# A change to a kernel

A Trainium2 kernel in raw Bass. Each change is traced through the code before it is run; then its result is given, and at the end why.

## The inputs

From the reference program:

~~~python
D_MODEL = 1024
BATCH = 1
SEQ = 1024
DEPTH = 1
DEC_BATCH = 8
DEC_SEQ = 1
PAST_LEN = 8192
PAGE_SIZE = 128
HEAD_DIM = 64
N_Q_HEADS = 8
N_KV_HEADS = 2
Q_PER_KV = N_Q_HEADS // N_KV_HEADS
ATTN_WIDTH = N_Q_HEADS * HEAD_DIM
KV_WIDTH = N_KV_HEADS * HEAD_DIM
WINDOW = 128
ROPE_THETA = 10000.0
GMLP_WIDTH = D_MODEL - ATTN_WIDTH
GMLP_GROUPS = 8
GMLP_GROUP_DIM = GMLP_WIDTH // GMLP_GROUPS
CHUNK = 128
MIX_WIDTH = ATTN_WIDTH + GMLP_WIDTH
Q_END = ATTN_WIDTH
K_END = Q_END + KV_WIDTH
V_END = K_END + KV_WIDTH
U_END = V_END + GMLP_WIDTH
IN_PROJ_WIDTH = U_END + GMLP_WIDTH
N_GROUPS = 4
EXPERTS_PER_GROUP = 8
N_EXPERTS = N_GROUPS * EXPERTS_PER_GROUP
TOP_K = 2
D_EXPERT = 256
EPS = 1e-6
NEG_INF = -1e30
kernel_name = "hymba_swa_sink_gmlp_hier_moe_step"
_drawn_inputs = setup_inputs
def setup_inputs(seed: int = 0) -> dict:
    key = jax.random.key(seed)
    ks = jax.random.split(key, 24)
    f32 = jnp.float32
    nrm = lambda k, shp, sc: jax.random.normal(k, shp, f32) * sc
    return {
        "x_prompt": nrm(ks[0], (BATCH, SEQ, D_MODEL), 1.0),
        "x_sample": nrm(ks[1], (DEC_BATCH, DEC_SEQ, D_MODEL), 1.0),
        "cache_swa_k": nrm(ks[2], (DEPTH, DEC_BATCH, WINDOW, N_KV_HEADS, HEAD_DIM), 1.0),
        "cache_swa_v": nrm(ks[3], (DEPTH, DEC_BATCH, WINDOW, N_KV_HEADS, HEAD_DIM), 1.0),
        "norm_mix_g": 1.0 + nrm(ks[4], (DEPTH, D_MODEL), 0.02),
        "w_in": nrm(ks[5], (DEPTH, D_MODEL, IN_PROJ_WIDTH), D_MODEL ** -0.5),
        "attn_sinks": nrm(ks[6], (DEPTH, N_Q_HEADS), 0.5),
        "gmlp_ln_g": 1.0 + nrm(ks[7], (DEPTH, GMLP_WIDTH), 0.02),
        "gmlp_ln_b": nrm(ks[8], (DEPTH, GMLP_WIDTH), 0.02),
        "gmlp_w_s": nrm(ks[9], (DEPTH, GMLP_GROUPS, CHUNK, CHUNK), CHUNK ** -0.5),
        "gmlp_b_s": 1.0 + nrm(ks[10], (DEPTH, GMLP_GROUPS, CHUNK), 0.1),
        "w_out": nrm(ks[11], (DEPTH, MIX_WIDTH, D_MODEL), MIX_WIDTH ** -0.5),
        "norm_ffn_g": 1.0 + nrm(ks[12], (DEPTH, D_MODEL), 0.02),
        "router_group_w": nrm(ks[13], (DEPTH, D_MODEL, N_GROUPS), D_MODEL ** -0.5),
        "router_group_b": nrm(ks[14], (DEPTH, N_GROUPS), 0.01),
        "router_expert_w": nrm(ks[15], (DEPTH, D_MODEL, N_GROUPS, EXPERTS_PER_GROUP), D_MODEL ** -0.5),
        "router_expert_b": nrm(ks[16], (DEPTH, N_GROUPS, EXPERTS_PER_GROUP), 0.01),
        "expert_w_gate": nrm(ks[17], (DEPTH, N_EXPERTS, D_MODEL, D_EXPERT), D_MODEL ** -0.5),
        "expert_w_up": nrm(ks[18], (DEPTH, N_EXPERTS, D_MODEL, D_EXPERT), D_MODEL ** -0.5),
        "expert_w_down": nrm(ks[19], (DEPTH, N_EXPERTS, D_EXPERT, D_MODEL), D_EXPERT ** -0.5),
        "final_norm_g": 1.0 + nrm(ks[20], (D_MODEL,), 0.02),
    }
def setup_inputs(seed=0):
    import zlib
    import numpy as np
    out = dict(_drawn_inputs(seed))
    spreads = {}
    factors = {'attn_sinks': 8.0,
     'gmlp_ln_g': 7.819,
     'gmlp_ln_b': 8.267,
     'router_group_b': 12.631,
     'router_expert_b': 3.974,
     'final_norm_g': 8.738,
     'norm_ffn_g': 2.668}
    for name, (base, spread) in spreads.items():
        noise = np.random.default_rng([zlib.crc32(name.encode()), seed]).standard_normal(out[name].shape)
        drawn = base * np.exp(spread * noise) if base else spread * noise
        out[name] = __import__('jax').numpy.asarray(drawn.astype(out[name].dtype))
    for name, factor in factors.items():
        out[name] = (out[name] * factor).astype(out[name].dtype)
    return out
~~~

## The kernel

This version passes the check below. Parts that the changes do not touch are left out, as marked.

~~~python
from contextlib import ExitStack
import concourse.bass as bass
from concourse import mybir
F32 = mybir.dt.float32
F32R = mybir.dt.float32r
BF16 = mybir.dt.bfloat16
I32 = mybir.dt.int32
U32 = mybir.dt.uint32
ALU = mybir.AluOpType
ACT = mybir.ActivationFunctionType
AX = mybir.AxisListType.X
P = 128
D = 1024
DC = D // P
N_PROMPT = 1024
N_SAMPLE = 8
N_TOK = N_PROMPT + N_SAMPLE
T_P = N_PROMPT // P
T = T_P + 1
HD = 64
# ... lines 21 to 28 left out
NGRP = 4
EPG = 8
NE = 32
# ... lines 32 to 39 left out
T_A = T - 3
# ... lines 41 to 59 left out
class Region:
    def __init__(self, nc, base, start, end):
        self.nc, self.base, self.at, self.end = nc, base, start, end
    def take(self, name, shape, dt):
        n = 1
        for s in shape[1:]:
            n *= s
        size = -(-n * (2 if dt == BF16 else 4) // 32) * 32
        got = self.nc.alloc_sbuf_tensor_at(name, shape, dt, offset=self.base + self.at)
        self.at += size
        assert self.at <= self.end, (name, self.at, self.end)
        return got
# ... lines 72 to 78 left out
def build(nc, x_rows, cache_k, cache_v, mix_g, w_in, sinks_b, sink_rows, ln_g, ln_b, w_s, b_sT, b_s, w_out, ffn_g,
# ... lines 80 to 84 left out
    y_d = nc.dram_tensor("y_d", [2 * T * P, D], F32).ap()
    ctx = ExitStack()
    with ctx:
# ... lines 88 to 91 left out
        psT = [bank("psT0"), bank("psT1")]
        psZ = [bank("psZ0"), bank("psZ1")]
        psS = bank("psS", 2)
        psO = bank("psO")
        psG = bank("psG")
        base = 16512
# ... lines 98 to 102 left out
        small = r3.take("small", [P, 64], F32)
# ... lines 104 to 142 left out
        csr = r3.take("csr", [P, HD], F32)
# ... lines 144 to 146 left out
        sinkr = r3.take("sinkr", [P, 1], F32)
        w00 = r3.take("w00", [P, NG], F32)
        b00 = r3.take("b00", [P, NG], F32)
        w_r = r3.take("w_r", [P, DC, HD], F32)
        b_rt = r3.take("b_rt", [P, NGRP + NE], F32)
# ... lines 152 to 157 stand in the diff
        ic_src = r_ic.take("ic_src", [P, 4], I32)
        ic_dst = r_ic.take("ic_dst", [P, 4], I32)
        r_s = Region(nc, base, r2.at, 147456)
        xs_t = Region(nc, base, r_s.at, r_s.at + 4 * D).take("xs_t", [N_SAMPLE, D], F32)
        vc_t = r_s.take("vc_t", [P, N_SAMPLE, P], F32)
# ... lines 163 to 172 left out
        for n, at in enumerate([0, 49152]):
            q1 = Region(nc, base, at, at + 32 * D)
# ... lines 175 to 188 left out
        x1b = s2.take("x1b", [P, D], F32)
        at4 = s2.at
        h_t = s2.take("h_t", [P, D], F32)
        hT = s2.take("hT", [P, DC, P], F32)
        at4_end = at3 = s_at
        at3_end = s_at + 16384
        junk2 = Region(nc, base, at3, at3 + 2 * D).take("junk2", [P, D], BF16)
        ffg = Region(nc, base, at3_end, at3_end + 4 * D).take("ffg", [P, D], F32)
# ... lines 197 to 205 left out
        tmp_e = s3b.take("tmp_e", [P, T, NE], F32)
        g8 = [s3b.take(f"g8_{n}", [P, T, EPG], F32) for n in range(6)]
# ... lines 208 to 220 left out
        for n, at in enumerate([90112, 65536, 0, 24576]):
# ... lines 222 to 259 left out
        def x1(t):
            if isinstance(t, int) and t == T_P:
                return x1b[:]
            return x1a[:, t, :] if isinstance(t, int) else x1a[:, bass.ds(t, 1), :].squeeze(1)
# ... lines 264 to 312 left out
        s_gmo = sem("s_gmo")
# ... lines 314 to 329 left out
        s_op = sem("s_op")
        s_x1 = sem("s_x1")
        s_sq2 = sem("s_sq2")
        s_r2 = sem("s_r2")
        s_fg2 = sem("s_fg2")
        s_h = sem("s_h")
        s_hst = sem("s_hst")
        s_hTp = sem("s_hTp")
        s_hTa = sem("s_hTa")
        s_hTv = sem("s_hTv")
        s_lg = sem("s_lg")
        s_lgo = sem("s_lgo")
        s_rv = sem("s_rv")
        s_ra = sem("s_ra")
        s_rp = sem("s_rp")
        s_idx = sem("s_idx")
        s_tc = sem("s_tc")
        s_wg = [sem(f"s_wg{n}") for n in range(4)]
        s_wd = [sem(f"s_wd{n}") for n in range(4)]
# ... lines 349 to 416 left out
        def _(sp):
# ... lines 418 to 422 left out
            def load_wo(n):
                if n < N_WO // 2:
                    for k in range(NKV):
                        sp.dma_start(wo_raw(n)[k * HD:(k + 1) * HD], wo_att[k][:, 2 * n:2 * n + 2, :]).then_inc(s_wo[n], 16)
# ... lines 427 to 433 left out
            sp.dma_start(cst[:, C_CS + HD:], consts[:, C_CS + HD:]).then_inc(s_small, 16)
            sp.dma_start(ws_raw[:], w_s.rearrange("g t s -> t g s")).then_inc(s_ws, 16)
            sp.dma_start(kc_t[:], cache_k.rearrange("b s n -> s b n")).then_inc(s_ws, 16)
            sp.dma_start(sink_t[:], sinks_b.to_broadcast([P, NQ])).then_inc(s_small, 16)
            sp.dma_start(lng[:], ln_g.to_broadcast([P, GW])).then_inc(s_small, 16)
            sp.dma_start(lnb[:], ln_b.to_broadcast([P, GW])).then_inc(s_small, 16)
# ... lines 440 to 444 left out
            with nc.allow_non_contiguous_dma(reason="eight elements"):
                sp.dma_start(w00[0:N_SAMPLE, :], w_s[:, 0:1, 0:1].rearrange("g a b -> (a b) g")
                             .to_broadcast([N_SAMPLE, NG])).then_inc(s_small, 16)
                sp.dma_start(b00[0:N_SAMPLE, :], b_sT[0:1, :].to_broadcast([N_SAMPLE, NG])).then_inc(s_small, 16)
            def stage1(t):
# ... lines 450 to 459 left out
                if not (isinstance(t, int) and t == 0):
                    sp.wait_ge(s_att, t)
                    sp.wait_ge(s_gmo, t)
# ... lines 463 to 472 left out
            sp.dma_start(w_r[:, :, 0:NGRP], w_rg.rearrange("(c p) n -> p c n", p=P)).then_inc(s_p2, 16)
            sp.dma_start(w_r[:, :, NGRP:NGRP + NE], w_re.rearrange("(c p) n -> p c n", p=P)).then_inc(s_p2, 16)
            with nc.allow_non_contiguous_dma(reason="one column of gains for each chunk"):
                sp.dma_start(ffgT[:], ffn_g.rearrange("o (c p) -> p (o c)", p=P)).then_inc(s_p2, 16)
            sp.dma_start(b_rt[:], b_r.to_broadcast([P, NGRP + NE])).then_inc(s_p2, 16)
# ... lines 478 to 488 left out
            def load_x1(t):
                sp.dma_start(x1(t), rows(x_rows, t)).then_inc(s_xr[t % 2], 16)
# ... lines 491 to 503 left out
            sp.wait_ge(s_gmo, T_P - 1)
# ... lines 505 to 512 left out
            sp.dma_start(ffg[:], ffn_g.to_broadcast([P, D])).then_inc(s_p2, 16)
            def load_gate_up(i, g, k, done):
                for j, w in enumerate((w_gate, w_up)):
                    at = g * EPG + i
                    src = w[at] if isinstance(at, int) else w[bass.ds(at, 1)].squeeze(0)
                    sp.dma_start(wg[k][:, j], src.rearrange("(p c) f -> p c f", c=DC)).then_inc(done, 16)
            def load_down(i, g, k, done):
                at = g * EPG + i
                src = w_down[at] if isinstance(at, int) else w_down[bass.ds(at, 1)].squeeze(0)
                sp.dma_start(wd[k][:], src.rearrange("(c p) n -> p c n", p=P)).then_inc(done, 16)
            def load_expert(k):
                load_gate_up(0, k, k, s_wg[k])
                load_down(0, k, k, s_wd[k])
# ... lines 526 to 528 left out
            def stage2(t):
                if 0 < t < T_P:
                    sp.wait_ge(s_op, 2 * t)
                    sp.wait_ge(s_mix, 16 * (t + 2))
                    load_m(t + 1)
                if t < T_P:
# ... lines 535 to 545 left out
                    if t > 0:
                        sp.wait_ge(s_x1, 2 * t - 1)
# ... lines 548 to 550 left out
                if t == 2:
                    sp.wait_ge(s_att, T_P)
                    sp.wait_ge(s_gmo, T_P)
# ... lines 554 to 559 left out
                    sp.dma_start(g_sample, vn_t[0:N_SAMPLE, :]).then_inc(s_kvout, 16)
                    load_expert(0)
                elif t == 6:
                    sp.dma_start(rows(mix_d, T_P), mix_t[:]).then_inc(s_mix, 16)
            for t in range(T):
                stage2(t)
# ... lines 566 to 573 stand in the diff
                load_gate_up(i, k, k, s_wg[k])
                sp.wait_ge(s_dn, i * NGRP + (k - 3))
                load_down(i, k, k, s_wd[k])
            with sp.Fori(1, EPG) as i:
                for k in range(NGRP):
                    stage4(i, k)
            def load_y(i, buf, k, done):
                t, n = final_tile(i)
                src = y_d.rearrange("(r k) n -> r k n", k=2)[:, k]
                sp.dma_start(buf[0:n], rows(src, t, n)).then_inc(done, 16)
            for b in range(2):
                sp.wait_ge(s_sc4[b], (NE - NGRP) // 2 * 16)
# ... lines 586 to 590 left out
            sp.dma_start(fing[:], fin_g.to_broadcast([P, D])).then_inc(s_gain, 16)
# ... lines 592 to 594 left out
            with sp.If(most > SLOTS):
                with sp.Fori(0, N_CHUNK - 1) as m:
                    with sp.Fori(0, EPG) as i:
                        for g in range(NGRP):
                            sp.wait_ge(o_ic, m * NE + i * NGRP + (g + 1))
# ... lines 600 to 607 left out
            for i in range(T + 1):
# ... lines 609 to 611 left out
                if i > 0:
                    t, n = final_tile(i - 1)
                    sp.wait_ge(s_fo, i)
                    sp.dma_start(rows(y_rows, t, n), x1(t)[0:n]).then_inc(s_out, 16)
# ... lines 616 to 618 left out
        def _(pe):
# ... lines 620 to 623 left out
            def set_up():
                pe.wait_ge(s_wmask, 1)
                for b in range(2):
# ... lines 627 to 629 left out
                    transposes(lambda j: ws_raw[:, 4 * b + j, :], 4, psT[b]).then_inc(s_tset, 1)
                pe.wait_ge(s_ws, 32)
                for b in range(2):
                    pe.wait_ge(s_eset_a if b == 0 else s_eset_v, 1)
                    transposes(lambda j: kc_t[:, 4 * b + j, :], 4, psT[b]).then_inc(s_tset, 1)
            def t_x(t):
                pe.wait_ge(s_x, 16 * (t + 1))
                for b in range(2):
# ... lines 638 to 641 left out
                    transposes(lambda j: x_t[:, (4 * b + j) * P:(4 * b + j + 1) * P], 4, psT[b]).then_inc(s_xTp, 1)
# ... lines 643 to 684 left out
            def t_qk(t):
                pe.wait_ge(s_qr, t + 1)
                if not (isinstance(t, int) and t == 0):
                    pe.wait_ge(s_gmo, t)
                transposes(lambda j: q_ro[:, j * P:(j + 1) * P], 4, psG).then_inc(s_qkTp, 1)
# ... lines 690 to 692 left out
                transposes(lambda j: k_ro[:], 1, psS).then_inc(s_qkTp, 1)
            def t_qk_sample():
                pe.wait_ge(s_qr, T)
                pe.wait_ge(s_sm, 2 * T_P)
                transposes(lambda j: q_ro[:, j * P:(j + 1) * P], 4, psS[:, 512:1024]).then_inc(s_qkTp, 1)
                pe.wait_ge(s_kr, T)
                transposes(lambda j: k_ro[:], 1, psS).then_inc(s_qkTp, 1)
# ... lines 700 to 714 left out
            def t_p(t, g):
                pe.wait_ge(s_pn, 2 * t + g + 1)
                for b in range(2):
                    if g == 1:
                        pe.wait_ge(s_pTa if b == 0 else s_pTv, 2 * t + 1)
                    if keys(t):
                        transposes(lambda j: s_t[g][:, 2 * b + j, P:2 * P], 2, psT[b]).then_inc(s_pTp, 1)
# ... lines 722 to 749 left out
            def t_u(t):
                pe.wait_ge(s_u, t + 1)
                pe.wait_ge(s_gma, t + 1)
                transposes(lambda j: u_t[:, j * P:(j + 1) * P], 4, psG).then_inc(s_uTp, 1)
# ... lines 754 to 801 left out
            def sample_rows():
                pe.wait_ge(s_sv, 2)
                pe.wait_ge(s_att, T_P)
                nc.tensor.matmul(psO[0:64, 128:129], prod[:], small[:, 0:1], start=True, stop=True).then_inc(s_sp, 1)
                nc.tensor.transpose(psO[0:64, 0:P], sT_s[:].rearrange("p g r -> p (g r)"), ident).then_inc(s_sp, 1)
            def sample_weights():
                pe.wait_ge(s_sv, 6)
                nc.tensor.transpose(psS[:, 0:64], s_s[:, 0:P], ident[0:64, 0:64]).then_inc(s_sp, 1)
# ... lines 810 to 822 left out
            def sample_out():
                pe.wait_ge(s_sgm, 1)
                for j in range(NG // 2):
                    last = nc.tensor.transpose(psS[:, 512 + j * N_SAMPLE:512 + (j + 1) * N_SAMPLE],
                                               vg_t[0:N_SAMPLE, j * P:(j + 1) * P], ident[0:N_SAMPLE, 0:N_SAMPLE])
                last.then_inc(s_sp, 1)
            def out_chunks(t, h, chunks):
                b = t % 2
                for c in chunks:
                    for n, (a, w) in enumerate(((mT_hi, wo_hi), (mT_lo, wo_hi), (mT_hi, wo_lo))):
                        last = nc.tensor.matmul(psZ[h][:], a[b][:, c, :], w[c // 4][:, c % 4, h * 512:(h + 1) * 512],
                                                start=(c == 0 and n == 0), stop=(c == DC - 1 and n == 2))
                return last
            def out_half(t, h):
                if h == 0:
                    pe.wait_ge(s_mh, t + 1)
                    pe.wait_ge(s_mlo, t + 1)
                pe.wait_ge(s_x1, 2 * t - 1 + h)
                if (t, h) == (2, 1):
# ... lines 842 to 847 stand in the diff
                    out_chunks(t, h, range(2, DC)).then_inc(s_op, 1)
                elif (t, h) in ((3, 1), (5, 1)):
                    for c in range(DC):
                        last = out_chunks(t, h, (c,))
                        (sample_scores if t == 3 else sample_values)(c)
                    last.then_inc(s_op, 1)
                else:
                    out_chunks(t, h, range(DC)).then_inc(s_op, 1)
            def out_first(n):
# ... lines 857 to 861 left out
                for h in range(2):
                    if n == 0:
                        pe.wait_ge(s_u if h == 0 else s_vg, T_P)
                    last = out_chunks(0, h, (2 * n, 2 * n + 1))
                    if n == N_WO - 1:
                        last.then_inc(s_op, 1)
            def t_h(t):
                pe.wait_ge(s_x1, 2 * t + 2)
                if t == 0:
                    pe.wait_ge(s_pTa, 2 * T_P)
                    pe.wait_ge(s_pTv, 2 * T_P)
                else:
                    pe.wait_ge(s_hTa, t)
                    pe.wait_ge(s_hTv, t)
# ... lines 876 to 890 stand in the diff
                                                start=(c < 2), stop=(c >= DC - 2), skip_group_check=True)
# ... lines 892 to 898 stand in the diff
                pe.wait_ge(s_hTv, T_P)
                for j in range(DC):
                    last = nc.tensor.transpose(psT[0][:, j * N_SAMPLE:(j + 1) * N_SAMPLE],
                                               x1b[0:N_SAMPLE, j * P:(j + 1) * P], ident[0:N_SAMPLE, 0:N_SAMPLE])
# ... lines 903 to 911 stand in the diff
                pe.wait_ge(s_lgo, 2 * t + 1)
                nc.tensor.matmul(psG[:, P:P + NGRP + NE], lgT[:], both[:], start=True, stop=True, skip_group_check=True)\
                    .then_inc(s_lg, 1)
            def stage2(t):
                out_half(t, 0)
                if t == 1:
                    t_p(T_P - 1, 1)
                elif t == 2:
                    route(0)
                    t_qk_sample()
                    t_h(1)
                else:
                    t_h(t - 1)
                out_half(t, 1)
                if t == 5:
                    sample_out()
# ... lines 928 to 933 stand in the diff
                    sample_rows()
                elif t == 4:
                    sample_weights()
            out_first(0)
            out_first(1)
# ... lines 939 to 948 left out
            def ranks(bank_, a, b):
                mm(bank_[:, 0:(b - a) * NE], tr_bf[:], m_bf[:, a:b, :].rearrange("p t e -> p (t e)"), start=(a == 0), stop=False)
                for j in range(a, b - 1):
                    last = mm(bank_[:, (j + 1 - a) * NE:(b - a) * NE].rearrange("p (t e) -> p t e", e=NE), on_bf[:],
                              m_bf[:, j:j + 1, :].to_broadcast([P, b - 1 - j, NE]), start=False, stop=(j == b - 2))
                return last
            def counts(bank_, a, b, first, n):
                for j in range(a, b):
                    k = 0 if first else j + 1 - a
                    last = mm(bank_[:, k * NE:n * NE].rearrange("p (t e) -> p t e", e=NE), on_bf[:],
# ... lines 959 to 970 stand in the diff
            def table_part(bank_, a, b, first, last_):
                for k in range(2):
                    for t in range(a, b):
                        last = mm(bank_[:, 0:3 * NE], oh_r[:, k, t, :], rhs_t[:, k, t, :],
                                  start=(first and t == a and k == 0), stop=(last_ and t == b - 1 and k == 1))
                return last
            pe.wait_ge(s_rv, 3)
            table_part(psZ[0], 0, T_A, True, False)
            keep_busy(20)
            pe.wait_ge(s_rv, 4)
            mm(psO[:, 0:(T - T_A) * NE], tr_bf[:], m_bf[:, T_A:T, :].rearrange("p t e -> p (t e)"), start=False, stop=False)
            counts(psO, T_A, T, False, T - T_A + 1).then_inc(s_rp, 1)
            pe.wait_ge(s_rv, 6)
            pe.wait_ge(s_tc, 1)
            table_part(psZ[0], T_A, T, False, True).then_inc(s_rp, 1)
            keep_busy(18)
            def table(ready, before, done):
# ... lines 988 to 992 left out
                last.then_inc(done, 1)
            def t_g(slot, done):
                for k in range(2):
                    transposes(lambda j: xg[slot][:, (4 * k + j) * P:(4 * k + j + 1) * P], 4, psT[k]).then_inc(done, 1)
            def gate_up(z, w, done):
                for c in range(DC):
                    last = nc.tensor.matmul(psZ[z][:], xgT[:, c, :], w[:, :, c, :], start=(c == 0), stop=(c == DC - 1))
                last.then_inc(done, 1)
# ... lines 1001 to 1014 left out
            def t_hid(done):
                transposes(lambda j: hid[:, j * P:(j + 1) * P], 2, psO).then_inc(done, 1)
            def down(w, done):
# ... lines 1018 to 1021 left out
                last.then_inc(done, 1)
# ... lines 1023 to 1028 left out
            def down_split(k, done, halves=(0, 1)):
# ... lines 1030 to 1036 left out
                if halves[-1] == 1:
                    last.then_inc(done, 1)
# ... lines 1039 to 1052 left out
            def stage4(e, k):
# ... lines 1054 to 1056 left out
                pe.wait_ge(s_wg[k], (e - k + 4) * 8)
# ... lines 1058 to 1079 left out
            pe.wait_ge(s_wd[3], NE // 4 * 16)
# ... lines 1081 to 1099 left out
        def _(act):
            act.dma_start(cst[:, 0:C_CS + HD], consts[:, 0:C_CS + HD]).then_inc(s_id, 16)
# ... lines 1102 to 1114 left out
            def set_up():
                act.wait_ge(s_tset, 1)
                copy(wsT[:, 0:4, :].rearrange("p g t -> p (g t)"), psT[0][:]).then_inc(s_eset_a, 1)
                act.wait_ge(s_tset, 3)
                copy(kcT[:, 0:4, :].rearrange("p g t -> p (g t)"), psT[0][:]).then_inc(s_eset_a, 1)
            def square(t):
# ... lines 1121 to 1124 left out
                nc.scalar.activation(junk[:], x_t[:], ACT.Square, accum_out=st[:, 0:1]).then_inc(s_sq, 1)
            def x_hi(t):
                for b in range(2):
# ... lines 1128 to 1130 left out
                    copy(xT_hi[:, 4 * b:4 * b + 4, :].rearrange("p c t -> p (c t)"), psT[b][:]).then_inc(s_xh, 1)
            def exps(t, g):
                act.wait_ge(s_nb, 2 * t + g + 1)
                for j in range(4):
                    h = 4 * g + j
                    nc.scalar.activation(s_t[g][:, j, keys(t):], s_t[g][:, j, keys(t):], ACT.Exp, bias=st[:, 8 + h:9 + h],
                                         accum_out=st[:, 16 + h:17 + h])
                nc.scalar.activation(st[:, 32 + 4 * g:36 + 4 * g], st[:, 24 + 4 * g:28 + 4 * g], ACT.Exp).then_inc(s_p, 1)
            def p_out(t, g):
# ... lines 1140 to 1144 left out
                if keys(t):
                    copy(own_pT(0), psT[0][:, 0:2 * P].rearrange("p (c q) -> p c q", q=P)).then_inc(s_pTa, 1)
                else:
                    copy(pT[:, 0:4, :].rearrange("p j t -> p (j t)"), psT[0][:]).then_inc(s_pTa, 1)
            def values(t):
# ... lines 1150 to 1159 left out
                nc.scalar.activation(v_new[0:n], z, ACT.Copy, scale=st[0:n, 2:3]).then_inc(s_v, 1)
# ... lines 1161 to 1167 left out
            def gelu_u(t):
# ... lines 1169 to 1175 left out
                nc.scalar.activation(u_t[0:n], z, ACT.Gelu, scale=st[0:n, 2:3]).then_inc(s_u, 1)
            def gelu_v(t):
# ... lines 1178 to 1184 left out
                nc.scalar.activation(vg_t[0:n], z, ACT.Gelu, scale=st[0:n, 2:3]).then_inc(s_vg, 1)
            def o_out(t):
# ... lines 1187 to 1189 left out
                copy(mix_t[:, 0:ATT], psO[:]).then_inc(s_att, 1)
            def q_out(t):
# ... lines 1192 to 1194 left out
                copy(qT[:].rearrange("p c t -> p (c t)"), psS[:, 512:1024] if isinstance(t, int) and t == T_P else psG[:]).then_inc(s_qT, 1)
# ... lines 1196 to 1199 left out
            def m_hi(t):
                b = t % 2
                act.wait_ge(s_ml[b], (t // 2 + 1) * 16)
                if t >= 2:
                    act.wait_ge(s_op, 2 * t - 2)
# ... lines 1205 to 1250 left out
            with act.Fori(2, T_P - 1) as t:
                stage1(t)
            stage1(T_P - 1)
            def sample_exps():
                act.wait_ge(s_sv, 4)
# ... lines 1256 to 1261 stand in the diff
                    act.wait_ge(s_sq2, t)
                nc.scalar.activation(junk2[:], x1(t), ACT.Square, accum_out=small[:, 20 + t:21 + t]).then_inc(s_sq2, 1)
            def h_out(t):
                act.wait_ge(s_hTp, t + 1)
                if not (isinstance(t, int) and t == 0):
                    act.wait_ge(s_lg, 2 * t - 1)
                copy(hT[:, 0:4, :].rearrange("p c t -> p (c t)"), psT[0][:]).then_inc(s_hTa, 1)
            def choice_exps(a, b, done):
                act.wait_ge(s_ra, done + 1)
                nc.scalar.activation(g8[0][:, a:b, 0:4], g8[0][:, a:b, 0:4], ACT.Exp).then_inc(s_sa, 1)
                act.wait_ge(s_ra, done + 2)
                nc.scalar.activation(c9[6][:, a:b], c9[6][:, a:b], ACT.Exp).then_inc(s_sa, 1)
            def gate_up_hi(e, k, p):
                act.wait_ge(s_wg[k], (e - k + 4) * 8)
# ... lines 1276 to 1281 left out
            def stage2(t):
# ... lines 1283 to 1290 left out
                elif t == 2:
                    o_out(T_P - 1)
                    q_out(T_P)
                    h_out(1)
                else:
                    h_out(t - 1)
                if t == 4:
# ... lines 1298 to 1304 stand in the diff
                    for p in range(3):
                        gate_up_hi(0, 0, p)
            exps(T_P - 1, 0)
            split_out(2)
            split_out(3)
# ... lines 1310 to 1312 left out
            square2(0)
            for t in range(1, T):
                stage2(t)
            act.wait_ge(s_fg2, 2)
            act.wait_ge(s_r2, T)
            act.wait_ge(s_hst, 16 * T_P)
            for k in range(2):
                last = nc.scalar.activation(h_t[:].rearrange("p (c q) -> p q c", c=DC)[:, 64 * k:64 * (k + 1)],
                                            psS[:, 512 * k:512 * (k + 1)].rearrange("p (q c) -> p q c", c=DC), ACT.Copy,
                                            scale=small[:, 10 + T_P:11 + T_P])
# ... lines 1323 to 1325 left out
            act.wait_ge(s_rv, 4)
# ... lines 1327 to 1331 left out
            def g_hi(e):
# ... lines 1333 to 1335 left out
                copy(xg_hi[:, 0:4, :].rearrange("p c t -> p (c t)"), psT[0][:]).then_inc(s_gTa, 1)
                act.wait_ge(s_gTp, 2 * e + 2)
                copy(xg_hi[:, 4:DC, :].rearrange("p c t -> p (c t)"), psT[1][:]).then_inc(s_gTa, 1)
# ... lines 1339 to 1343 left out
            def hid_out(e):
# ... lines 1345 to 1347 left out
                copy(hidT_hi[:].rearrange("p c t -> p (c t)"), psO[:, 0:256]).then_inc(s_dTh, 1)
            def down_hi(e, k):
                act.wait_ge(s_wd[k], (e - k + 4) * 4)
# ... lines 1351 to 1353 left out
            def y_out(e, b):
# ... lines 1355 to 1357 left out
                copy(y_t[b][:], psS[:]).then_inc(s_ya, 1)
            def stage4(e, k):
# ... lines 1360 to 1365 left out
                if isinstance(e, int) and e == NE - 1:
                    act.wait_ge(s_dTp, NE)
                    copy(hidT[:].rearrange("p c t -> p (c t)"), psO[:, 0:256]).then_inc(s_dTh, 1)
# ... lines 1369 to 1395 left out
            with act.If(most > SLOTS):
                with act.Fori(0, (N_CHUNK - 1) * NE) as n:
                    act.wait_ge(o_gTp, 2 * n + 1)
                    copy(xgT[:, 0:4, :].rearrange("p c t -> p (c t)"), psT[0][:]).then_inc(o_gTa, 1)
# ... lines 1400 to 1402 left out
                    copy(hidT[:].rearrange("p c t -> p (c t)"), psO[:, 0:256]).then_inc(o_dT, 1)
                    act.wait_ge(o_dn, n + 1)
                    copy(y_t[0][:, 0:512], psS[:, 0:512]).then_inc(o_ya, 1)
            act.wait_ge(o_done, 1)
            def sq_final(i):
# ... lines 1408 to 1412 left out
                nc.scalar.activation(fst[0:n, i, 1:2], fst[0:n, i, 0:1], ACT.Identity, bias=small[0:n, 3:4]).then_inc(s_fsq, 1)
# ... lines 1414 to 1416 left out
        def _(dve):
# ... lines 1418 to 1420 left out
            stt = nc.vector.scalar_tensor_tensor
            cp = nc.vector.tensor_copy
            nc.vector.memset(w_r[:, :, NGRP + NE:], 0.0)
            nc.vector.memset(logits[:, T_P, :], 0.0)
            nc.vector.memset(small[:, 0:1], 1.0).then_inc(s_zero, 1)
# ... lines 1426 to 1428 left out
            tt(xsT[:], psG[:, 0:DC * N_SAMPLE].rearrange("p (c b) -> p c b", b=N_SAMPLE),
               gmix[:].unsqueeze(2).to_broadcast([P, DC, N_SAMPLE]), ALU.mult).then_inc(s_xsT, 1)
# ... lines 1431 to 1445 left out
            def set_up():
                dve.wait_ge(s_tset, 2)
                cp(wsT[:, 4:8, :].rearrange("p g t -> p (g t)"), psT[1][:]).then_inc(s_eset_v, 1)
                dve.wait_ge(s_tset, 4)
                cp(kcT[:, 4:8, :].rearrange("p g t -> p (g t)"), psT[1][:]).then_inc(s_eset_v, 1)
# ... lines 1451 to 1532 left out
            def norm_v(t):
# ... lines 1534 to 1542 left out
                stt(out=vn_t[:], in0=vn_t[:], scalar=st[:, 6:7], in1=lnb[:], op0=ALU.mult, op1=ALU.add).then_inc(s_vn, 1)
# ... lines 1544 to 1547 left out
            def k_out(t):
                dve.wait_ge(s_qkTp, 2 * t + 2)
                cp(kT[:, P:2 * P], psS[:, 0:P]).then_inc(s_kT, 1)
# ... lines 1551 to 1609 left out
            tt(w_r[:, :, 0:NGRP + NE], w_r[:, :, 0:NGRP + NE], ffgT[:].unsqueeze(2).to_broadcast([P, DC, NGRP + NE]), ALU.mult)\
                .then_inc(s_fg2, 1)
# ... lines 1612 to 1627 left out
            def sample_cache_scores():
                dve.wait_ge(s_sp, 1)
                cp(sT_s[:], psS[:].rearrange("p (g r) -> p g r", g=NKV)[:, :, 0:32]).then_inc(s_sv, 1)
# ... lines 1631 to 1640 left out
            def sample_maxima():
                dve.wait_ge(s_sp, 3)
                cp(s_s[:, 0:P], psO[0:64, 0:P])
                cp(s_s[:, P:P + 1], psO[0:64, 128:129]).then_inc(s_sv, 1)
# ... lines 1645 to 1656 left out
            def sample_weights_out():
                dve.wait_ge(s_sp, 4)
                cp(pT_s[:], psS[:, 0:64]).then_inc(s_sv, 1)
                dve.wait_ge(s_sp, 5)
                cp(d_s[:], psS[0:N_SAMPLE, 512:576]).then_inc(s_sv, 1)
# ... lines 1662 to 1668 left out
            def sample_rows_out():
                dve.wait_ge(s_sp, 7)
                cp(mix_t[:, ATT:D].rearrange("p (j q) -> p j q", j=NG // 2)[:, :, 0:N_SAMPLE],
                   psS[:, 512:512 + 4 * N_SAMPLE].rearrange("p (j b) -> p j b", b=N_SAMPLE)).then_inc(s_sv, 1)
            red = nc.vector.tensor_reduce
            gmax, gidx, m1, m2, i1, i2, lo, hi = c9[0], c9[2], c9[3], c9[4], c9[5], c9[7], c9[10], c9[11]
            def over(x, a, b, n):
                return x[:, a:b].unsqueeze(2).to_broadcast([P, b - a, n])
            def numbers(a, b, n):
                return cst[:, C_IO:C_IO + n].unsqueeze(1).to_broadcast([P, b - a, n])
            def first_of(eq, a, b, n, idx, onehot):
                step(stt(out=eq, in0=eq, scalar=-64.0, in1=numbers(a, b, n), op0=ALU.mult, op1=ALU.add))
                step(red(idx[:, a:b], eq, AX, ALU.min))
                step(stt(out=onehot, in0=numbers(a, b, n), scalar=-64.0, in1=over(idx, a, b, n), op0=ALU.add,
                         op1=ALU.is_equal))
            def choose_group(a, b):
                t = slice(a, b)
                lg, oh = logits[:, t, 0:NGRP], g8[1][:, t, 0:4]
                step(red(gmax[:, t], lg, AX, ALU.max))
                tt(g8[0][:, t, 0:4], lg, over(gmax, a, b, 4), ALU.subtract).then_inc(s_ra, 1)
# ... lines 1689 to 1698 stand in the diff
                esel, e2, eq, oh = g8[2][:, t, :], g8[3][:, t, :], g8[4][:, t, :], g8[5][:, t, :]
                step(red(m1[:, t], esel, AX, ALU.max))
                step(tt(eq, esel, over(m1, a, b, 8), ALU.is_equal))
                first_of(eq, a, b, 8, i1, oh)
                step(stt(out=e2, in0=oh, scalar=NEG, in1=esel, op0=ALU.mult, op1=ALU.add))
                step(red(m2[:, t], e2, AX, ALU.max))
                step(tt(eq, e2, over(m2, a, b, 8), ALU.is_equal))
                step(stt(out=eq, in0=eq, scalar=-64.0, in1=numbers(a, b, 8), op0=ALU.mult, op1=ALU.add))
                step(red(i2[:, t], eq, AX, ALU.min))
                tt(c9[6][:, t], m2[:, t], m1[:, t], ALU.subtract).then_inc(s_ra, 1)
                tt(gidx[:, t], gidx[:, t], cst[:, C_INV + a:C_INV + b], ALU.add)
                tt(lo[:, t], i1[:, t], i2[:, t], ALU.min)
                step(tt(hi[:, t], i1[:, t], i2[:, t], ALU.max))
                stt(out=lo[:, t], in0=lo[:, t], scalar=float(NGRP), in1=gidx[:, t], op0=ALU.mult, op1=ALU.add)
                step(stt(out=hi[:, t], in0=hi[:, t], scalar=float(NGRP), in1=gidx[:, t], op0=ALU.mult, op1=ALU.add))
# ... lines 1714 to 1729 left out
            def one_hots(a, b, done):
                for k in range(2):
                    tt(oh_r[:, k, a:b], cst[:, C_SLOT:C_SLOT + P].unsqueeze(1).to_broadcast([P, b - a, P]),
                       rk[:, k, a:b].unsqueeze(2).to_broadcast([P, b - a, P]), ALU.is_equal).then_inc(done, 1)
            def residual(t, h):
                if h == 0:
                    dve.wait_ge(s_xr[t % 2], (t // 2 + 1) * 16)
                dve.wait_ge(s_op, 2 * t + h + 1)
                part = x1(t)[:, h * 512:(h + 1) * 512]
                tt(part, part, psZ[h][:], ALU.add).then_inc(s_x1, 1)
            def h_rows(t):
                dve.wait_ge(s_r2, t + 1)
                dve.wait_ge(s_x1, 2 * t + 2)
# ... lines 1743 to 1746 left out
                stt(out=h_t[:].rearrange("p (c q) -> p q c", c=DC), in0=x1(t).rearrange("p (q c) -> p q c", c=DC),
                    scalar=small[:, 10 + t:11 + t], in1=ffg[:].rearrange("p (q c) -> p q c", c=DC), op0=ALU.mult, op1=ALU.mult)\
                    .then_inc(s_h, 1)
            def h_out(t):
                dve.wait_ge(s_hTp, t + 1)
                if not (isinstance(t, int) and t == 0):
                    dve.wait_ge(s_lg, 2 * t - 1)
                cp(hT[:, 4:8, :].rearrange("p c t -> p (c t)"), psT[1][:]).then_inc(s_hTv, 1)
            def pairs_out(t):
                dve.wait_ge(s_lg, 2 * t + 1)
                cp(lgT[:], psG[:, 0:P]).then_inc(s_lgo, 1)
            def logits_out(t):
                if t < T_P - 1:
                    dve.wait_ge(s_lg, 2 * t + 2)
# ... lines 1761 to 1767 stand in the diff
                    op0=ALU.mult, op1=ALU.add).then_inc(s_lgo, 1)
            def gate_up_lo(e, k, p):
                dve.wait_ge(s_wg[k], (e - k + 4) * 8)
# ... lines 1771 to 1776 stand in the diff
                if t < T_P:
                    m_lo(t + 1)
                if t > 2:
                    logits_out(t - 2)
                if early:
                    dve.wait_ge(s_lgo, 2 * T_A)
                    choose_group(0, T_A)
                if last:
                    dve.wait_ge(s_rp, 1)
                    rank_of(0, T_A, psS)
# ... lines 1787 to 1804 left out
                else:
                    if t == 4:
                        sample_maxima()
                    elif t == 5:
                        sample_weights_out()
                    h_out(t - 1)
                if early:
                    choose_experts(0, T_A)
                    cp(tr_bf[:], cst[:, C_TR:C_TR + P])
                    nc.vector.memset(on_bf[:], 1.0).then_inc(s_rv, 1)
                if last:
                    table_columns(0, T_A)
                    one_hots(0, T_A, s_rv)
                if t != 2:
                    residual(t, 0)
                if t == 3:
# ... lines 1821 to 1829 stand in the diff
                    h_rows(t)
                if t == 3:
                    sample_gmlp()
                elif t == 5:
                    sample_values_out()
                    sample_rows_out()
                elif t == T_A:
# ... lines 1837 to 1848 left out
            residual(0, 0)
            residual(0, 1)
            gm_out(e)
            norm_p(e, 1)
            h_rows(0)
# ... lines 1854 to 1866 stand in the diff
            choose_experts(T_A, T).then_inc(s_rv, 1)
            table_columns(T_A, T)
            dve.wait_ge(s_rp, 2)
            rank_of(T_A, T, psO)
            one_hots(T_A, T, s_rv)
            def table_out(link, bank_, done):
                a, b, c = bank_[:, 0:NE], bank_[:, NE:2 * NE], bank_[:, 2 * NE:3 * NE]
                ts(tab2[:, 0, :], c, 0.0, OOB, ALU.is_equal, ALU.mult)
                cp(tab[:, 0:NE], a)
                link(cp(tab[:, NE:2 * NE], c))
                link(stt(out=tab2[:, 1, :], in0=b, scalar=float(P), in1=tab[:, 0:NE], op0=ALU.mult, op1=ALU.add))
                tt(idx_src[:], tab2[:, 1, :], tab2[:, 0, :], ALU.add).then_inc(done, 1)
                link(stt(out=tab2[:, 2, :], in0=tab2[:, 1, :], scalar=2.0, in1=tab[:, NE:2 * NE], op0=ALU.mult, op1=ALU.add))
                stt(out=idx_dst[:], in0=tab2[:, 2, :], scalar=-1.0, in1=tab2[:, 0, :], op0=ALU.add, op1=ALU.add).then_inc(done, 1)
            dve.wait_ge(s_rp, 3)
            table_out(step, psZ[0], s_idx)
            step(red(c9[9][:, 0:1], psO[:, (T - T_A) * NE:(T - T_A + 1) * NE], AX, ALU.max))
            cp(cnt_i, c9[9][:, 0:1]).then_inc(s_idx, 1)
# ... lines 1885 to 1901 left out
            def down_lo(e, k):
                dve.wait_ge(s_wd[k], (e - k + 4) * 4)
# ... lines 1904 to 1952 left out
            with dve.If(most > SLOTS):
                link = Chain(dve, o_step)
# ... lines 1955 to 1960 left out
                with dve.Fori(0, N_CHUNK - 1) as m:
# ... lines 1962 to 1970 left out
                    with dve.Fori(0, NE) as e:
# ... lines 1972 to 1974 left out
                        cp(ic_dst[:, 0:1], idx_dst[:, bass.ds(e, 1)]).then_inc(o_ic, 1)
                        dve.wait_ge(o_gTp, 2 * n + 2)
                        cp(xgT[:, 4:8, :].rearrange("p c t -> p (c t)"), psT[1][:]).then_inc(o_gTv, 1)
# ... lines 1978 to 1980 left out
                        cp(y_t[0][:, 512:D], psS[:, 512:D]).then_inc(o_ya, 1)
# ... lines 1982 to 1990 left out
            def sum_rows(i):
                t, n = final_tile(i)
                dve.wait_ge(s_yy[i % 4], (i // 4 + 1) * 16)
                stt(out=x1(t)[0:n], in0=yy[i % 4][0:n], scalar=w_of[0:n, 1, t:t + 1], in1=x1(t)[0:n],
                    op0=ALU.mult, op1=ALU.add).then_inc(s_ysum, 1)
            def scale_rows(i):
# ... lines 1997 to 1999 left out
                stt(out=x1(t)[0:n], in0=x1(t)[0:n], scalar=fst[0:n, i, 2:3], in1=fing[0:n], op0=ALU.mult,
# ... lines 2001 to 2007 left out
        @block.gpsimd
        def _(pool):
            link = Chain(pool, pool_step)
            ptt = nc.gpsimd.tensor_tensor
            nc.gpsimd.memset(wo_stage[0][:, 0:D], 0.0).then_inc(s_zx, 1)
# ... lines 2013 to 2022 stand in the diff
                rsqrt(st[:, 2:3], st[:, 0:1], st[:, 1:2], s_rstd)
            def ln_scale(t):
                pool.wait_ge(s_var, t + 1)
                rsqrt(st[:, 6:7], st[:, 4:5], st[:, 5:6], s_lnr, mean=False)
            row_scale(0)
# ... lines 2028 to 2030 left out
            n1 = link.n
            with pool.Fori(0, T_P) as t:
                link.n = 3 * t + n1
                row_scale(t + 1)
                ln_scale(t)
            link.n = n1 + 3 * T_P
            def h_scale(t):
                pool.wait_ge(s_sq2, t + 1)
# ... lines 2039 to 2046 stand in the diff
            def scatter(k, rows_, done):
                nc.gpsimd.indirect_dma_start(y_d, bass.IndirectOffsetOnAxis(rows_.bitcast(U32), 0), y_t[k][:], None,
                                             bounds_check=2 * T * P - 1, oob_is_err=False).then_inc(done, 16)
            def gather4(e):
                if e >= 4:
# ... lines 2052 to 2082 left out
            for i in range(T):
                n = final_tile(i)[1]
                pool.wait_ge(s_fsq, 2 * i + 2)
                ptt(fst[0:n, i, 2:3], fst[0:n, i, 1:2], small[0:n, 1:2], ALU.pow).then_inc(s_fr, 1)
# ... lines 2087 to 2155 left out
~~~

## The check

Each version is built for the chip and then run in the instruction-level simulator with its race detector on. The run must end, and the outputs must be finite and agree with the reference within bounds. A version can fail by a data race, a semaphore race, a deadlock, NaN or inf, wrong values, a read of memory that it has not written, or a refusal by the build. The simulator fills memory that was never written with NaN and refuses most reads of bytes that still belong to an earlier tile.

## Change 1, to the kernel above

~~~diff
--- before.py
+++ after.py
@@ -152,6 +152,7 @@
         logits = r3.take("logits", [P, T, NGRP + NE], F32)
         ffgT = r3.take("ffgT", [P, DC], F32)
         both = r3.take("both", [P, NGRP + NE], F32)
+        xs_hT = Region(nc, base, 89088, 89344).take("xs_hT", [P, DC * N_SAMPLE], F32)
         lgT = Region(nc, base, 199904, 200416).take("lgT", [P, P], F32)
         r_ic = Region(nc, base, 212736, 212800)
         assert r3.at <= r_ic.at
@@ -566,8 +567,9 @@
             sp.wait_ge(s_op, 2 * T)
             load_expert(1)
             store_h(T_P)
-            load_expert(2)
+            load_gate_up(0, 2, 2, s_wg[2])
             sp.wait_ge(s_ga[0], 16)
+            load_down(0, 2, 2, s_wd[2])
             load_expert(3)
             def stage4(i, k):
                 sp.wait_ge(s_gu, i * NGRP + (k - 3))
@@ -842,6 +844,14 @@
                     out_chunks(t, h, range(0, 2))
                     route_sum(0)
                     out_chunks(t, h, range(2, DC)).then_inc(s_op, 1)
+                elif (t, h) == (T_P, 0):
+                    out_chunks(t, h, range(0, 2))
+                    route_sum(t - 2)
+                    out_chunks(t, h, range(2, 5))
+                    pe.wait_ge(s_rv, 1)
+                    ranks(psS, 0, T_A).then_inc(s_rp, 1)
+                    counts(psO, 0, T_A, True, T - T_A + 1)
+                    out_chunks(t, h, range(5, DC)).then_inc(s_op, 1)
                 elif t > 2 and h == 0:
                     out_chunks(t, h, range(0, 2))
                     route_sum(t - 2)
@@ -876,15 +886,16 @@
                 for j in range(DC):
                     last = nc.tensor.transpose(psT[j // 4][:, (j % 4) * P:(j % 4 + 1) * P], x1(t)[:, j * P:(j + 1) * P], ident)
                 last.then_inc(s_hTp, 1)
-            def route(t):
-                pe.wait_ge(s_hTa, t + 1)
-                pe.wait_ge(s_hTv, t + 1)
-                if t == 0:
-                    pe.wait_ge(s_fg2, 1)
-                    pe.wait_ge(s_gmo, T_P)
-                else:
-                    pe.wait_ge(s_lgo, 2 * t)
-                for c in range(DC):
+            def route(t, chunks=range(DC)):
+                if chunks[0] == 0:
+                    pe.wait_ge(s_hTa, t + 1)
+                    pe.wait_ge(s_hTv, t + 1)
+                    if t == 0:
+                        pe.wait_ge(s_fg2, 1)
+                        pe.wait_ge(s_gmo, T_P)
+                    else:
+                        pe.wait_ge(s_lgo, 2 * t)
+                for c in chunks:
                     if t < T_P - 1:
                         half = slice((c % 2) * HD, (c % 2 + 1) * HD)
                         last = nc.tensor.matmul(psG[half, 0:P], w_r[:, c, :], hT[:, c, :],
@@ -892,7 +903,8 @@
                     else:
                         last = nc.tensor.matmul(psG[:, 0:NGRP + NE], hT[:, c, :], w_r[:, c, 0:NGRP + NE],
                                                 start=(c == 0), stop=(c == DC - 1))
-                last.then_inc(s_lg, 1)
+                if chunks[-1] == DC - 1:
+                    last.then_inc(s_lg, 1)
             def t_h_sample():
                 pe.wait_ge(s_x1, 2 * T)
                 pe.wait_ge(s_hTa, T_P)
@@ -903,9 +915,8 @@
                 last.then_inc(s_hTp, 1)
             def route_sample():
                 pe.wait_ge(s_hTv, T)
-                pe.wait_ge(s_lgo, 2 * T_P - 1)
                 for c in range(DC):
-                    last = nc.tensor.matmul(psG[0:N_SAMPLE, 0:NGRP + NE], hT[:, 0, c * N_SAMPLE:(c + 1) * N_SAMPLE],
+                    last = nc.tensor.matmul(psG[0:N_SAMPLE, HD:HD + NGRP + NE], xs_hT[:, c * N_SAMPLE:(c + 1) * N_SAMPLE],
                                             w_r[:, c, 0:NGRP + NE], start=(c == 0), stop=(c == DC - 1))
                 last.then_inc(s_lg, 1)
             def route_sum(t):
@@ -928,6 +939,11 @@
                 if t == 1:
                     pv(T_P - 1, 1)
                     t_h(0)
+                elif t == T_P:
+                    route(t - 1, range(0, DC // 2))
+                    t_h_sample()
+                    route(t - 1, range(DC // 2, DC))
+                    route_sample()
                 else:
                     route(t - 1)
                 if t == 3:
@@ -959,12 +975,7 @@
                               m_bf[:, j:j + 1, :].to_broadcast([P, n - k, NE]), start=(first and j == a), stop=(not first and j == b - 1))
                 return last
             stage2(T_P - 1)
-            pe.wait_ge(s_rv, 1)
-            ranks(psS, 0, T_A).then_inc(s_rp, 1)
-            counts(psO, 0, T_A, True, T - T_A + 1)
             stage2(T_P)
-            t_h_sample()
-            route_sample()
             def keep_busy(n):
                 for _ in range(n):
                     nc.tensor.matmul(psZ[1][:, 0:P], ident, ident, start=True, stop=True, skip_group_check=True)
@@ -1256,6 +1267,12 @@
                 nc.scalar.activation(s_s[:, 0:129], s_s[:, 0:129], ACT.Exp, bias=st[0:64, 40:41], scale=SCALE,
                                      accum_out=st[0:64, 42:43])
                 nc.scalar.activation(st[0:64, 43:44], st[0:64, 41:42], ACT.Exp).then_inc(s_sa, 1)
+            def square_half(h):
+                act.wait_ge(s_x1, 2 * T_P + 1 + h)
+                if h == 0:
+                    act.wait_ge(s_sq2, T_P)
+                nc.scalar.activation(junk2[:, 512 * h:512 * (h + 1)], x1b[:, 512 * h:512 * (h + 1)], ACT.Square,
+                                     scale=D ** -0.5, accum_out=small[:, 6 + h:7 + h]).then_inc(s_sq2, 1)
             def square2(t):
                 act.wait_ge(s_x1, 2 * t + 2)
                 if t > 0:
@@ -1298,7 +1315,11 @@
                     sample_exps()
                 elif t == T_P - 1:
                     choice_exps(0, T_A, 0)
-                square2(t)
+                if t < T_P:
+                    square2(t)
+                else:
+                    square_half(0)
+                    square_half(1)
                 if t == T_A:
                     act.wait_ge(s_sp, 7)
                     act.wait_ge(s_kvout, 5 * 16)
@@ -1689,10 +1710,8 @@
                 step(tt(oh, lg, over(gmax, a, b, 4), ALU.is_equal))
                 first_of(oh, a, b, 4, gidx, oh)
                 le = logits[:, t, NGRP:].rearrange("p t (g e) -> p t g e", g=NGRP)
-                for g in range(NGRP):
-                    o = g8[1][:, t, g:g + 1].to_broadcast([P, b - a, EPG])
-                    last = tt(tmp_e[:, t, g * EPG:(g + 1) * EPG], le[:, :, g, :], o, ALU.mult)
-                step(last)
+                step(tt(tmp_e[:, t, :].rearrange("p t (g e) -> p t g e", g=NGRP), le,
+                        oh.unsqueeze(3).to_broadcast([P, b - a, NGRP, EPG]), ALU.mult))
                 step(red(g8[2][:, t, :], tmp_e[:, t, :].rearrange("p t (g e) -> p t e g", g=NGRP), AX, ALU.add))
             def choose_experts(a, b):
                 t = slice(a, b)
@@ -1761,7 +1780,7 @@
                     at = P
                 else:
                     dve.wait_ge(s_lg, T_P + t)
-                    at = 0
+                    at = 0 if t < T_P else HD
                 dve.wait_ge(s_r2, t + 1)
                 n = P if t < T_P else N_SAMPLE
                 stt(out=logits[0:n, t, :], in0=psG[0:n, at:at + NGRP + NE], scalar=small[0:n, 10 + t:11 + t], in1=b_rt[0:n],
@@ -1771,6 +1790,12 @@
                 dve.wait_ge(s_wgh, N_PIECE * e + p + 1)
                 c = slice(2 * p, 2 * p + 2)
                 tt(wg_lo[k][:, :, c, :], wg[k][:, :, c, :], wg_hi[p][:].bitcast(F32), ALU.subtract).then_inc(s_wgl, 1)
+            def sample_mult(k):
+                dve.wait_ge(s_x1, 2 * T_P + 1 + k)
+                d = slice(512 * k, 512 * (k + 1))
+                last = tt(psS[:, d], x1(T_P)[:, d], ffg[:, d], ALU.mult)
+                if k == 1:
+                    last.then_inc(s_fg2, 1)
             def stage2(t):
                 last = t == T_P
                 early = t == T_P - 1
@@ -1821,9 +1846,11 @@
                     sample_cache_scores()
                 elif t == 4:
                     sample_weights()
+                if last:
+                    sample_mult(0)
                 residual(t, 1)
                 if last:
-                    logits_out(t - 1)
+                    sample_mult(1)
                 else:
                     pairs_out(t - 1)
                 if not last:
@@ -1854,13 +1881,8 @@
             for t in range(1, T):
                 stage2(t)
             dve.wait_ge(s_hTp, T)
-            dve.wait_ge(s_lg, 2 * T_P - 1)
-            cp(hT[:, 0, 0:DC * N_SAMPLE], psT[0][:, 0:DC * N_SAMPLE]).then_inc(s_hTv, 1)
-            dve.wait_ge(s_x1, 2 * T)
-            for k in range(2):
-                d = slice(512 * k, 512 * (k + 1))
-                last = tt(psS[:, d], x1(T_P)[:, d], ffg[:, d], ALU.mult)
-            last.then_inc(s_fg2, 1)
+            cp(xs_hT[:], psT[0][:, 0:DC * N_SAMPLE]).then_inc(s_hTv, 1)
+            logits_out(T_P - 1)
             logits_out(T_P)
             dve.wait_ge(s_lgo, 2 * T - 2)
             choose_group(T_A, T)
@@ -2013,10 +2035,11 @@
             nc.gpsimd.memset(small[:, 1:2], -0.5)
             nc.gpsimd.memset(small[:, 2:3], 1.0 / D)
             link(nc.gpsimd.memset(small[:, 3:4], EPS))
-            def rsqrt(out, src, tmp, done, n=P, mean=True):
+            def rsqrt(out, src, tmp, done, n=P, mean=True, extra=None):
+                mean = mean and extra is None
                 if mean:
                     link(ptt(tmp, src, small[0:n, 2:3], ALU.mult))
-                link(ptt(tmp, tmp if mean else src, small[0:n, 3:4], ALU.add))
+                link(ptt(tmp, tmp if mean else src, small[0:n, 3:4] if extra is None else extra, ALU.add))
                 ptt(out, tmp, small[0:n, 1:2], ALU.pow).then_inc(done, 1)
             def row_scale(t):
                 pool.wait_ge(s_sq, t + 1)
@@ -2039,8 +2062,12 @@
                 rsqrt(small[:, 10 + t:11 + t], small[:, 20 + t:21 + t], small[:, 30 + t:31 + t], s_r2)
             h_scale(0)
             ln_scale(T_P)
-            for t in range(1, T):
+            for t in range(1, T_P):
                 h_scale(t)
+            pool.wait_ge(s_sq2, T_P + 1)
+            link(ptt(small[:, 6:7], small[:, 6:7], small[:, 3:4], ALU.add))
+            pool.wait_ge(s_sq2, T_P + 2)
+            rsqrt(small[:, 10 + T_P:11 + T_P], small[:, 6:7], small[:, 8:9], s_r2, extra=small[:, 7:8])
             def gather(k, rows_, done):
                 nc.gpsimd.indirect_dma_start(xg[k][:], None, h_d, bass.IndirectOffsetOnAxis(rows_.bitcast(U32), 0),
                                              bounds_check=T * P - 1, oob_is_err=False).then_inc(done, 16)
~~~

### Trace

1. The diff, hunk by hunk.
 - `xs_hT`, [P, 64] F32, 256 bytes at 89088..89344.
 - SP: expert 2's down load moves behind `s_ga[0]`.
 - PE `out_half(8,0)`: `route_sum(6)`, `ranks` (psS) and `counts` (psO) are interleaved with the chunks.
 - `route` takes a chunk range.
 - `route_sample` loses `s_lgo >= 2*T_P-1`, reads `xs_hT`, and writes psG[0:8, 64:100].
 - PE `stage2(8)` interleaves `route(7)`, `t_h_sample` and `route_sample`.
 - ACT `square_half` uses small 6 and 7; `s_sq2` gains one.
 - `choose_group` does one product over [n,4,8].
 - `logits_out(8)` reads from column HD.
 - DVE `sample_mult` is split around `residual(8,1)`; `logits_out(7)` moves after the `xs_hT` copy.
 - Pool: the last scale comes from two half sums.

2. Waits in `out_half(8,0)`. Does `route_sum(6)` or `s_rv >= 1` deadlock? `route_sum(6)` needs `s_lgo >= 13`, which `pairs_out(6)` gives in DVE `stage2(7)`. `s_rv` 1 comes from `choose_experts(0, T_A)` in the same stage. DVE `stage2(8)` needs `s_lg >= 14` and `s_rp >= 1`, both of which come from `out_half(8,0)`, itself gated by `s_x1 >= 15`, that is `residual(7,0)`. There is no cycle.

3. `s_lg` and `s_lgo` counts. `route` and `route_sum` for t=0..6 give 14; `route(7)` gives 15 through `chunks[-1] == DC - 1`; `route_sample` gives 16. `logits_out(7)` waits for T_P+7 = 15, `logits_out(8)` for 16. `s_lgo` then reaches 16 = 2*T-2, which DVE awaits before `choose_group(T_A, T)`. `route(7)` waits for `s_lgo >= 14`, given by `logits_out(6)` early in DVE `stage2(8)`. The counts agree.

4. Half squares. `s_sq2` reaches 8 after t=7; `square_half(0)` waits for `s_x1` 17 and `s_sq2` 8 and makes it 9, and the second half makes it 10. Pool waits for 9, then 10. With `scale=D ** -0.5` the square sums to half means, so small6 + EPS + small7 under power -0.5 is the right value. Pool uses two links, as `h_scale` does, so the chain count is unchanged. Whether small columns 6 to 8 have another user stands in left-out lines; the printed uses are 0 to 3, 10 to 18, 20 to 28 and 30 to 38.

5. `sample_mult`. It reads x1b halves after `s_x1` 17 and 18. psS bank 0 was last written by `ranks`, and `rank_of(0, T_A, psS)` reads it earlier on the same engine behind `s_rp >= 1`. PE is in psZ[1] or psT[0] at that time. ACT reads psS after `s_fg2 >= 2`, incremented by k=1 only. This holds.

6. `choose_group`. The output is [P,n,4,8], `le` has steps 36, 8, 1, and `oh` has steps 8, 1, 0: three free dims each. The values equal those of the removed loop, and `step` follows as before.

7. SP reorder. `load_down(0, 2, 2, ...)` now waits for `s_ga[0]` 16, a gather that needs none of the expert weights loaded behind that wait in the printed lines. `s_wd[2]` still gets its one increment before any wait for it. No hang shows.

8. psT and `t_h_sample`. It waits `s_x1 >= 18`, `s_hTa >= 8` and `s_hTv >= 8`, so both halves of h_out(7) have left psT. The open `route(7)` group is in psG, another bank, so its bits survive. DVE's copy waits `s_hTp >= 9`. Good.

9. Who else owns bytes 89088..89344? The list `[90112, 65536, 0, 24576]` has four entries, matching the four expert slots. One `wg` slot is [P, 2, 8, 256] F32 = 16384 bytes and one `wd` is [P, 2, 1024] F32 = 8192 bytes: 24576 together. That equals 90112 - 65536 and 24576 - 0, so slot 1 appears to fill 65536..90112 exactly. The body of that loop is left out, but the arithmetic leaves no spare byte, and 89088 falls in the last 1 KiB, in `wd[1]` if gate and up come first.

10. When is slot 1 loaded? SP runs `sp.wait_ge(s_op, 2 * T)` and at once `load_expert(1)`, a store of h coming only after. `s_op` 18 is incremented at the end of `out_half(8,1)`. `xs_hT` is written later still: `residual(8,1)` waits for `s_op` 18, then `s_x1` 18, then the transposes, then `cp(xs_hT[:], ...)`. So the load into slot 1 is released before the copy, and nothing makes the load wait for `route_sample`, nor the copy wait for the load. DMA writes and the DVE write and PE reads of the same bytes are unordered: a race if slot 1 lies as step 9 finds.

11. psG without the removed wait. After `route(7)`, PE waits only `s_hTv >= T` and writes psG[0:8, 64:100]. DVE runs `cp(xs_hT[:], ...).then_inc(s_hTv, 1)` and next `logits_out(7)`, which reads psG[0:128, 0:36]. Does anything put that read before the PE write? `s_hTv` 9 is incremented by the instruction in front of the read, and the read's own increment, `s_lgo` 15, is no longer awaited. `logits_out(7)` starts on `s_lg` 15, which fires as PE reaches `route_sample`. So PE writes and DVE reads the same bank and quadrant 0 at about the same time.

12. Do disjoint columns help? The Trainium skill's PSUM page states that a TensorE write with a VectorE read on one bank and 32-partition quadrant collides whether or not the bytes overlap, and that the hardware does not arbitrate. Columns 0..35 and 64..99 lie in one 2 KiB bank, and partitions 0..7 in the read's first quadrant. Moving to HD removes only the byte overlap; the bank conflict remains.

13. Weighing. Counts, values and deadlock checks close. Two unordered pairs remain: psG in step 11, resting wholly on printed lines, and `xs_hT` against the load of expert 1, resting on slot arithmetic. Both are data races, and each is met before wrong numbers could be compared. The forecast is that the race detector stops the run.

Verdict before the run: it fails with a data race (chance of passing: 13 in 100).

### Result

The version failed with a data race.

~~~text
RaceCondition: Single-core race (core 0)
WRITE(xs_hT_99) without proper synchronization with prior op WRITE(wd1_169) that updates s_wd1 to 16, but this WRITE only waited on s_wd1 >= 0. The prior op is SDMA packets on HWDGE queue of SP (qSPDynamicHW) engines 0,1,2,3,4,5,6,7,8,9,10,11,12,13,14,15 (#95 on engine 0).
Prior Instruction I-397 :  SP DMACopy out=[dt.float32@wd1_169_set:[[2048, 128], [1024, 2], [1, 1024]]] in=[dt.float32@w_down_set+2097152:[[1024, 128], [131072, 2], [1, 1024]]] queue=qSPDynamicHW mode=Copy oob_is_err=True cce_op=AluOpType.bypass single_packet=False ant_dge_precooked=True  update:S[s_wd1]+=16
Current Instruction I-5003 : DVE TensorCopy wait:S[s_hTp]>=9 out=[dt.float32@xs_hT_99_set:[[64, 128], [1, 64]]] in=[dt.float32@psT0_set:[[512, 128], [1, 64]]]  update:S[s_hTv]++1
~~~

## Trying a fix

Steps 9 and 10 found it: `xs_hT_99` lies inside `wd1_169`. I-397 is the `s_wd1` load, I-5003 the DVE copy, whose only wait is `s_hTp` 9. That wait already frees `hT` chunk 0. Step 11's `psG` pair needs its removed wait back.

~~~diff
--- before.py
+++ after.py
@@ -153,5 +153,4 @@
         ffgT = r3.take("ffgT", [P, DC], F32)
         both = r3.take("both", [P, NGRP + NE], F32)
-        xs_hT = Region(nc, base, 89088, 89344).take("xs_hT", [P, DC * N_SAMPLE], F32)
         lgT = Region(nc, base, 199904, 200416).take("lgT", [P, P], F32)
         r_ic = Region(nc, base, 212736, 212800)
@@ -916,6 +915,7 @@
             def route_sample():
                 pe.wait_ge(s_hTv, T)
+                pe.wait_ge(s_lgo, 2 * T_P - 1)
                 for c in range(DC):
-                    last = nc.tensor.matmul(psG[0:N_SAMPLE, HD:HD + NGRP + NE], xs_hT[:, c * N_SAMPLE:(c + 1) * N_SAMPLE],
+                    last = nc.tensor.matmul(psG[0:N_SAMPLE, HD:HD + NGRP + NE], hT[:, 0, c * N_SAMPLE:(c + 1) * N_SAMPLE],
                                             w_r[:, c, 0:NGRP + NE], start=(c == 0), stop=(c == DC - 1))
                 last.then_inc(s_lg, 1)
@@ -1882,5 +1882,5 @@
                 stage2(t)
             dve.wait_ge(s_hTp, T)
-            cp(xs_hT[:], psT[0][:, 0:DC * N_SAMPLE]).then_inc(s_hTv, 1)
+            cp(hT[:, 0, 0:DC * N_SAMPLE], psT[0][:, 0:DC * N_SAMPLE]).then_inc(s_hTv, 1)
             logits_out(T_P - 1)
             logits_out(T_P)
~~~

`s_hTp` 9 follows `route(7)` chunks 0 to 3 on PE; chunks 4 to 7 never read `hT[:, 0]`, so the copy needs no further wait. `s_lgo` 15 needs only `s_lg` 15 and `s_r2` 8, so `route_sample` cannot deadlock. The early load no longer meets the copy. Remaining risk: left-out users of small columns 6 to 8, and the moved `load_down`. Chance of passing: 85 in 100.

The patched version passed the check.

The pass bears out that the move to `hT` removes the reported pair. That the restored wait closes the psG pair follows from the code, since no run reported that pair. Neither part was run alone, nor was the patched version run on a chip. It cures the fault, keeps the interleaving and gives up the overlap of `route_sample` with `logits_out(7)`.

"`s_lgo` 15 needs only": it also stands behind the copy's `s_hTp` 9. "lies inside": the message shows an overlap; the exact span rests on left-out lines.

## Why change 1 failed

A DMA write on SP's queue followed by an engine write to shared bytes needs a completion wait between them; this rests on the unsynchronised pair reported and on the code's waits. Before the change the copy went to `hT`, behind `s_lg` 15.

The psG rule is the PSUM page's: one engine at a time in a bank and quadrant. With `logits_out(7)` moved behind the copy, the removed wait would have enforced it.

A chip would be harmed too: the Trainium skill's DMA page says only the full completion count shows that data landed, so expert weights or the sample's transposed rows can be overwritten.

The trace in hindsight. Steps 9 and 10 decided it. Step 9 rested on the left-out slot loop and on a guessed order of gate, up and down; the run settles that `wd1` and `xs_hT` overlap. If the slot's bounds and sizes are as step 9 adds them up, that puts `wd[1]` after gate and up, because placed first it would end at 73728.

Step 2, "`s_rv` 1 comes from `choose_experts(0, T_A)`": the increment is on `nc.vector.memset(on_bf[:], 1.0).then_inc(s_rv, 1)`, after that call. Step 5, "PE is in psZ[1] or psT[0] at that time": by `s_x1` 18 it may also be in psG, in `route(7)`; psS stays untouched.

Steps 4 and 7 leaned partly on left-out lines.

The psG pair of steps 11 and 12 follows from the code and the PSUM page, but no run reported it. Step 13 calls it a data race, though its two accesses share no byte (columns 0..35 and 64..99): it is a bank collision. The patched version lacks it, because the restored wait puts the read before the write.

To carry over. When a change gives a new buffer a fixed address, add up the bytes of every tile whose span overlaps the buffer's, and check that a wait or an explicit drain puts each conflicting access to that tile, a load's write included, before or after the buffer's use. A load released by an event that also leads to the new write is not ordered against that write by the event. When a wait between two engines on one PSUM bank is removed, moving to other columns of that bank does not replace it.
